# A change to a kernel

A Trainium2 kernel in Tile. Each change is traced through the code before it is run; then its result is given, and at the end why.

## The inputs

From the reference program:

~~~python
D_MODEL = 1024
BATCH = 1
SEQ = 512
DEPTH = 1
DEC_BATCH = 8
DEC_SEQ = 8
PAST_LEN = 4096
PAGE_SIZE = 128
M_HEADS = 4
M_HEAD_DIM = 128
M_WIDTH = M_HEADS * M_HEAD_DIM
M_CONV = 4
M_CHUNK = 64
R_HEADS = 8
R_HEAD_DIM = 64
R_WIDTH = R_HEADS * R_HEAD_DIM
R_DECAY_LORA = 64
R_A_LORA = 64
R_GATE_LORA = 128
R_COLS = 3 * R_WIDTH + R_DECAY_LORA + R_A_LORA + R_GATE_LORA
D_FF = 2816
F_CONV = 3
PLE_DIM = 256
EPS = 1e-6
GN_EPS = 64e-5
M_QK = 0
M_V = 2 * M_WIDTH
M_O = 3 * M_WIDTH
M_I = 4 * M_WIDTH
M_F = M_I + M_HEADS
M_END = M_F + M_HEADS
R_START = M_END
R_END = R_START + R_COLS
G_START = R_END
N_IN = G_START + 2 * D_MODEL
RC_R = 0
RC_K = R_WIDTH
RC_V = 2 * R_WIDTH
RC_W = 3 * R_WIDTH
RC_A = RC_W + R_DECAY_LORA
RC_G = RC_A + R_A_LORA
kernel_name = "mlstm_rwkv7_gated_hybrid_step"
_first_inputs = setup_inputs
_narrow_inputs = setup_inputs
~~~

The reference program's inputs, by name, type and shape:

~~~text
x_prompt: float32 [1, 512, 1024]
x_sample: float32 [8, 8, 1024]
state_mlstm_conv: float32 [1, 8, 3, 1024]
state_mlstm_C: float32 [1, 8, 4, 128, 128]
state_mlstm_n: float32 [1, 8, 4, 128]
state_mlstm_m: float32 [1, 8, 4]
state_rwkv_shift: float32 [1, 8, 1792]
state_rwkv_S: float32 [1, 8, 8, 64, 64]
state_ffn_conv: float32 [1, 8, 2, 2816]
p_prompt: float32 [1, 1, 512, 256]
p_sample: float32 [1, 8, 8, 256]
norm1_g: float32 [1, 1024]
w_in: float32 [1, 1024, 5896]
m_conv_w: float32 [1, 4, 1024]
m_conv_b: float32 [1, 1024]
m_i_bias: float32 [1, 4]
m_f_bias: float32 [1, 4]
m_norm_g: float32 [1, 512]
w_branch_m: float32 [1, 512, 1024]
r_mix: float32 [1, 1792]
r_w0: float32 [1, 512]
r_w2: float32 [1, 64, 512]
r_a0: float32 [1, 512]
r_a2: float32 [1, 64, 512]
r_g2: float32 [1, 128, 512]
r_kk: float32 [1, 512]
r_ka: float32 [1, 512]
r_rk: float32 [1, 8, 64]
r_ln_g: float32 [1, 512]
r_ln_b: float32 [1, 512]
w_branch_r: float32 [1, 512, 1024]
w_out: float32 [1, 1024, 1024]
norm2_g: float32 [1, 1024]
f_up: float32 [1, 1024, 5632]
f_conv_w: float32 [1, 3, 2816]
f_conv_b: float32 [1, 2816]
f_down: float32 [1, 2816, 1024]
ple_norm_g: float32 [1, 1024]
ple_gate_w: float32 [1, 1024, 1024]
ple_proj: float32 [1, 256, 1024]
final_norm_g: float32 [1024]
~~~

## The kernel

This version passes the check below. Parts that the changes do not touch are left out, as marked.

~~~python
import math
import numpy as np
import concourse.bass as bass
from concourse import mybir
F32 = mybir.dt.float32
F32R = mybir.dt.float32r
AF = mybir.ActivationFunctionType
ALU = mybir.AluOpType
AX = mybir.AxisListType
PSUM = bass.MemoryType.PSUM
DRAM = bass.MemoryType.DRAM
P = 128
D = 1024
TP = 512
NB = 8
TS = 8
T = TP + NB * TS
HF = T // 2
KD = D // P
NFF = 22
RT = 14
EPS = 1e-6
GN_EPS = 64e-5
KSC = 128.0 ** -0.5
DEC = math.exp(-0.5)
PLAN = ("r0 m0 g0 g1 g2 r1 m1 g3 g4 g5 r2 m2 g6 g7 g8 m3 r3 g9 g10 g11 g12 g13 g14 g15").split()
VEC = {}
# ... lines 28 to 35 left out
NV = _n
CST = {}
# ... lines 38 to 42 left out
NC_ = _n
def constants():
    c = np.zeros((P, NC_), np.float32)
    def put(name, a):
        c[:a.shape[0], CST[name]:CST[name] + a.shape[1]] = a
# ... lines 48 to 71 left out
def build(tc, nc, I, O):
    from contextlib import ExitStack
    V, S, G, TE, SY = nc.vector, nc.scalar, nc.gpsimd, nc.tensor, nc.sync
    st0 = ExitStack()
    def pool(stack, name, bufs=1, space=None, **kw):
        if space is not None:
            kw["space"] = space
        return stack.enter_context(tc.tile_pool(name=name, bufs=bufs, **kw))
    with st0:
        cp = pool(st0, "const")
        wp = pool(st0, "wts")
        ps = pool(st0, "ps", space=PSUM)
        dr = pool(st0, "dram", space=DRAM)
        def bank(tag="m", name="pm"):
            return ps.tile([P, 512], F32, tag=tag, name=name, bufs=4)
        vec = cp.tile([P, NV], F32, name="vec")
        cst = cp.tile([P, NC_], F32, name="cst")
        def vcol(name, k=0, rows=P):
            return vec[0:rows, VEC[name] + k:VEC[name] + k + 1]
        def cc(name, w=P, rows=P, off=0):
            a = CST[name] + off
            return cst[0:rows, a:a + w]
        ident = cc("ident")
        ones = cc("ones")
        def wload(src, nk, m=P):
            wr = wp.tile([P, 4, P], F32, tag="wr", name="wr", bufs=4)
            wh = wp.tile([P, 4, P], F32R, tag="wh", name="wh", bufs=3)
            wl = wp.tile([P, 4, P], F32R, tag="wl", name="wl", bufs=3)
            SY.dma_start(wr[:, 0:nk, 0:m], src)
            S.copy(wh[:, 0:nk, 0:m], wr[:, 0:nk, 0:m])
            V.tensor_tensor(wl[:, 0:nk, 0:m], wr[:, 0:nk, 0:m], wh[:, 0:nk, 0:m], ALU.subtract)
            return wh, wl
        def mm3(pss, wh, wl, j, m, xh, xl, start, stop):
            for hf in range(2):
                TE.matmul(pss[hf][0:m, 0:HF], wh[:, j, 0:m], xh[:, hf * HF:(hf + 1) * HF], start=start, stop=False)
            for hf in range(2):
                TE.matmul(pss[hf][0:m, 0:HF], wh[:, j, 0:m], xl[:, hf * HF:(hf + 1) * HF], start=False, stop=False)
            for hf in range(2):
                TE.matmul(pss[hf][0:m, 0:HF], wl[:, j, 0:m], xh[:, hf * HF:(hf + 1) * HF], start=False, stop=stop)
        def dense(src, xs, m=P):
            pss = [bank("d", "pd") for _ in range(2)]
            n = len(xs)
            for k0 in range(0, n, 4):
                nk = min(4, n - k0)
                wh, wl = wload(src[:, k0:k0 + nk, :], nk, m)
                for j in range(nk):
                    k = k0 + j
                    mm3(pss, wh, wl, j, m, xs[k][0], xs[k][1], k == 0, k == n - 1)
            return pss
        def split(pl, tag, src, bufs=1, scale=None):
            xh = pl.tile([P, T], F32R, tag=tag + "h", name=tag + "h", bufs=bufs)
            xl = pl.tile([P, T], F32R, tag=tag + "l", name=tag + "l", bufs=bufs)
            S.copy(xh, src)
            V.tensor_tensor(xl, src, xh, ALU.subtract)
            return xh, xl
        def token_blocks():
            return [(w, slice(w * P, (w + 1) * P), P) for w in range(4)] + [(4, slice(TP, T), 64)]
        nhalf = cp.tile([P, 1], F32, name="nhalf")
        G.memset(nhalf, -0.5)
        def inv_sqrt(t, n):
            G.tensor_tensor(t, t, nhalf[0:t.shape[0], :].to_broadcast([t.shape[0], n]), ALU.pow)
        def to_rows(pl, cols, g, tag):
            bc = pl.tile([P, 5, P], F32, tag=tag, name="bc")
            S.copy(bc.rearrange("p w (g x) -> p w g x", g=g), cols.unsqueeze(3).to_broadcast([P, 5, g, P // g]))
            a, b = bank(), bank()
            for w, c, n in token_blocks():
                o = a[:, c] if w < 4 else b[:, 0:64]
                TE.transpose(o, bc[0:n, w, :], ident[0:n, 0:n])
            return a, b
        def rms_scale(pl, sq_tiles):
            pm = bank()
            n = len(sq_tiles)
            cols = pl.tile([P, 5, 1], F32, tag="rsc", name="rsc")
            G.memset(cols, 1.0)
            for w, c, m in token_blocks():
                for i, sq in enumerate(sq_tiles):
                    TE.matmul(pm[0:m, w:w + 1], sq[:, c], ones[:, 0:1], start=i == 0, stop=i == n - 1)
            V.tensor_scalar(cols[:, 0:4, 0], pm[:, 0:4], 1.0 / D, EPS, ALU.mult, ALU.add)
            V.tensor_scalar(cols[0:64, 4, :], pm[0:64, 4:5], 1.0 / D, EPS, ALU.mult, ALU.add)
            inv_sqrt(cols[:, :, 0], 5)
            return to_rows(pl, cols, 1, "rsb")
        def scale_rows(out, x, g, rs):
            V.scalar_tensor_tensor(out[:, 0:TP], x[:, 0:TP], g, rs[0], ALU.mult, ALU.mult)
            V.scalar_tensor_tensor(out[:, TP:T], x[:, TP:T], g, rs[1][:, 0:64], ALU.mult, ALU.mult)
        def evac_pad(dst, pss, pre):
            S.copy(dst[:, pre:pre + HF], pss[0][:, 0:HF])
            S.copy(dst[:, pre + HF:pre + TP], pss[1][:, 0:TP - HF])
            d = dst[:, pre + TP:pre + TP + NB * (pre + TS)].rearrange("p (b x) -> p b x", b=NB)
            S.copy(d[:, :, pre:pre + TS], pss[1][:, TP - HF:HF].rearrange("p (b x) -> p b x", b=NB))
        def smp(t, pre):
            return t[:, pre + TP:pre + TP + NB * (pre + TS)].rearrange("p (b x) -> p b x", b=NB)
# ... lines 163 to 166 left out
        d_pp = [dr.tile([P, T], F32, name=f"d_pp{m}") for m in range(8)]
        d_th = [dr.tile([P, T], F32, name=f"d_th{m}") for m in range(16)]
        d_y = [dr.tile([P, T], F32, name=f"d_y{m}") for m in range(8)]
        def sum_squares(pl, xt):
            acc = pl.tile([P, T], F32, tag="acc", name="acc")
            for k in range(KD):
                if k == 0:
                    V.tensor_tensor(acc, xt[0], xt[0], ALU.mult)
                else:
                    sq = pl.tile([P, T], F32, tag="sq", name="sq", bufs=2)
                    S.activation(sq, xt[k], AF.Square)
                    V.tensor_tensor(acc, acc, sq, ALU.add)
            return acc
        with ExitStack() as stn:
# ... lines 181 to 183 left out
            for k in range(2):
                pt = npool.tile([P, T], F32, name=f"pe{k}")
                SY.dma_start(pt, I["pe"][k])
                pts.append(pt)
            xt = []
            for k in range(KD):
                t = npool.tile([P, T], F32, name=f"x{k}")
                SY.dma_start(t, I["x"][k])
                xt.append(t)
                if k == 0:
                    SY.dma_start(cst, I["cst"])
                    SY.dma_start(vec, I["vec"])
            for k in range(2):
                pes.append(split(npool, f"pes{k}", pts[k]))
            rs = rms_scale(npool, [sum_squares(npool, xt)])
            for k in range(KD):
                xn = npool.tile([P, T], F32, tag="xnf", name="xnf", bufs=2)
                scale_rows(xn, xt[k], vcol("norm1_g", k), rs)
                xs1.append(split(xpool, f"xa{k}", xn))
            for m in range(8):
                pss = dense(I["ple_proj"][m], pes)
                t = npool.tile([P, T], F32, tag="ppo", name="ppo", bufs=2)
# ... lines 206 to 210 left out
        rp = pool(stR, "rwkv")
        def zeroed(pl, shape, name, val=0.0, dt=F32):
            t = pl.tile(shape, dt, name=name)
            G.memset(t, val)
            return t
        stm = mp.tile([P, KD, 24], F32, name="stm")
        SY.dma_start(stm, I["st_mconv"])
        sts = rp.tile([P, RT, NB], F32, name="sts")
        SY.dma_start(sts, I["st_shift"])
        m0 = mp.tile([4, NB], F32, name="m0")
        SY.dma_start(m0, I["st_m"])
        o_mconv = mp.tile([P, KD, 27], F32, name="o_mconv")
        o_shift = rp.tile([P, RT, 9], F32, name="o_shift")
        dv = cp.tile([P, 64], F32, name="dv")
# ... lines 225 to 233 left out
        V.tensor_scalar(oka, vec[:, VEC["r_ka"]:VEC["r_ka"] + 4], -0.5, 1.0, ALU.mult, ALU.add)
        nkk_v = dv[:, 30:34]
        V.tensor_scalar(nkk_v, vec[:, VEC["r_kk"]:VEC["r_kk"] + 4], -1.0, None, ALU.mult)
        hng = dv[:, 34:38]
        V.tensor_scalar(hng, vec[:, VEC["m_norm_g"]:VEC["m_norm_g"] + 4], 0.5, None, ALU.mult)
        def r_tile(j, tag, bufs=1):
            pss = dense(I["w_in"][j], xs1)
            zr = rp.tile([P, 585], F32, tag="zr", name="zr", bufs=2)
# ... lines 242 to 247 left out
            tm = rp.tile([P, 584], F32, tag="zt", name="zt", bufs=1)
            S.activation(tm, zr[:, 1:585], AF.Copy, scale=omix[:, j:j + 1])
            xm = rp.tile([P, T], F32, tag=tag, name=tag, bufs=bufs)
# ... lines 251 to 260 left out
        rmask = rp.tile([P, T], F32, name="rmask")
# ... lines 262 to 264 left out
        NPP = 1
        QS = [zeroed(rp, [P, 2, 5, 64], f"QS_{i}") for i in range(NPP)]
        TS_ = [zeroed(rp, [P, 2, 4, 64], f"TS_{i}") for i in range(NPP)]
        WP = [zeroed(rp, [P, 592], f"WP_{i}", 1.0) for i in range(NPP)]
        YT = [zeroed(rp, [P, 5, P], f"YT_{i}") for i in range(NPP)]
        SD = [zeroed(rp, [P, P], f"SD_{i}") for i in range(2)]
        S0D = zeroed(rp, [P, NB, P], "S0D")
        def rwkv_pair(p):
            pb = p % NPP
            xr = r_tile(p, "xr")
            xk = r_tile(4 + p, "xk")
            xv = r_tile(8 + p, "xv")
            S0C = rp.tile([P, NB, 64], F32, tag="S0C", name="S0C")
            SY.dma_start(S0C, I["st_S"][p])
            for h in range(2):
                SY.dma_start(S0D[64 * h:64 * h + 64, :, 64 * h:64 * h + 64], I["st_S"][p, 64 * h:64 * h + 64])
            lw = rp.tile([P, P], F32, tag="lw", name="lw")
            SY.dma_start(lw, I["lora_wa"][:, p * P:(p + 1) * P])
            lg = rp.tile([P, P], F32, tag="lg", name="lg")
            SY.dma_start(lg, I["lora_g"][:, p * P:(p + 1) * P])
            def lora(w, rows, x, fn):
                for hf in range(2):
                    pm = bank()
                    TE.matmul(pm[:, 0:HF], w[rows, :], x[rows, hf * HF:(hf + 1) * HF], start=True, stop=True)
                    fn(pm[:, 0:HF], slice(hf * HF, (hf + 1) * HF))
            sp = rp.tile([P, T], F32, tag="t1", name="sp")
            lora(lw, slice(0, 64), xwa, lambda pm, c: S.activation(sp[:, c], pm, AF.Tanh, bias=hw0[:, p:p + 1], scale=0.5))
            V.tensor_scalar(sp, sp, 1.0, None, ALU.add)
            cs = rp.tile([P, T], F32, tag="t2", name="cs")
            V.tensor_tensor_scan(cs, rmask, sp, 0.0, ALU.mult, ALU.add)
            tha = rp.tile([P, T], F32, tag="t3", name="tha")
            lora(lw, slice(64, 128), xwa, lambda pm, c: S.activation(tha[:, c], pm, AF.Tanh, bias=ha0[:, p:p + 1], scale=0.5))
            W = WP[pb]
            Wp = W[:, 0:520].rearrange("p (c x) -> p c x", c=8)
            Ws = W[:, 520:592].rearrange("p (c x) -> p c x", c=8)
            sc = -0.5 * DEC
            S.activation(Wp[:, :, 1:65], cs[:, 0:TP].rearrange("p (c x) -> p c x", c=8), AF.Exp, scale=sc)
            S.activation(Ws[:, :, 1:9], cs[:, TP:T].rearrange("p (c x) -> p c x", c=8), AF.Exp, scale=sc)
            winv = rp.tile([P, T], F32, tag="t4", name="winv")
            S.activation(winv, cs, AF.Exp, scale=-sc)
            sq = rp.tile([P, T], F32, tag="t2", name="sq")
            S.activation(sq, xk, AF.Square, scale=vcol("r_kk", p))
            nkk = rp.tile([P, T], F32, tag="t5", name="nkk")
            pm = bank()
            kc = rp.tile([P, 5, 2], F32, tag="kc", name="kc")
            G.memset(kc, 1.0)
            for w, c, m in token_blocks():
                TE.matmul(pm[0:m, 2 * w:2 * w + 2], sq[:, c], cc("bones")[:, 0:128:64], start=True, stop=True)
            V.tensor_scalar(kc[:, 0:4, :], pm[:, 0:8].rearrange("p (w g) -> p w g", g=2), 1e-24, None, ALU.max)
            V.tensor_scalar(kc[0:64, 4, :], pm[0:64, 8:10], 1e-24, None, ALU.max)
            inv_sqrt(kc.rearrange("p w g -> p (w g)"), 10)
            scale_rows(nkk, xk, nkk_v[:, p:p + 1], to_rows(rp, kc, 2, "t2"))
            AR = rp.tile([P, 9 * P], F32, tag="AR", name="AR")
            BK = rp.tile([P, 9 * P], F32, tag="BK", name="BK")
            def slots(t, inner):
                a = t[:, 0:1024].rearrange("p (i s x) -> p i s x", i=4, s=4)
                return (a[:, :, 1:3, :] if inner else a[:, :, 0:4:3, :]), t[:, 1024 + 64 * inner:1024 + 64 * inner + 64]
            def pr(t):
                return t[:, 0:TP].rearrange("p (i s x) -> p i s x", i=4, s=2)
            def Wv(o):
                return W[:, 0:520].rearrange("p (i s x) -> p i s x", i=4, s=2)[:, :, :, o:o + 64], Ws[:, :, o:o + 8]
            def put(t, inner, a, b, bs=None):
                d, ds = slots(t, inner)
                V.tensor_tensor(d, pr(a), b if bs is not None else pr(b), ALU.mult)
                if bs is None:
                    V.tensor_tensor(ds, a[:, TP:T], b[:, TP:T], ALU.mult)
                else:
                    V.tensor_tensor(ds.rearrange("p (b x) -> p b x", b=NB), a[:, TP:T].rearrange("p (b x) -> p b x", b=NB), bs, ALU.mult)
            w1, w1s = Wv(1)
            w0, w0s = Wv(0)
            put(AR, 0, xr, w1, w1s)
            put(AR, 1, nkk, w0, w0s)
            na = rp.tile([P, T], F32, tag="t2", name="na")
            V.tensor_scalar(na, tha, -0.5, -0.5, ALU.mult, ALU.add)
            V.tensor_tensor(na, na, winv, ALU.mult)
            put(BK, 1, nkk, na)
            k2 = rp.tile([P, T], F32, tag="t1", name="k2")
            S.activation(k2, tha, AF.Identity, scale=hka[:, p:p + 1], bias=oka[:, p:p + 1])
            V.tensor_tensor(k2, k2, xk, ALU.mult)
            put(BK, 0, k2, winv)
            bon = rp.tile([P, T], F32, tag="bon", name="bon")
            V.scalar_tensor_tensor(bon, xr, vcol("r_rk", p), k2, ALU.mult, ALU.mult)
            for hf in range(2):
                c = slice(hf * HF, (hf + 1) * HF)
                pm = bank()
                TE.matmul(pm[:, 0:HF], cc("bones"), bon[:, c], start=True, stop=True)
                V.tensor_tensor(bon[:, c], pm[:, 0:HF], xv[:, c], ALU.mult)
            G0 = rp.tile([P, 2, 5, P], F32, tag="G0", name="G0")
            G1 = rp.tile([P, 2, 4, P], F32, tag="G1", name="G1")
            def gmat(out, h, c):
                r = slice(64 * h, 64 * h + 64)
                TE.matmul(out, BK[r, c * P:(c + 1) * P], AR[r, c * P:(c + 1) * P], start=True, stop=True)
            for par in range(2):
                for h in range(2):
                    pm = bank()
                    for i in range(4):
                        gmat(pm[:, i * P:(i + 1) * P], h, 2 * i + par)
                    Gd = (G0, G1)[par]
                    mk = cc(f"mk{par}").unsqueeze(1).to_broadcast([P, 4, P])
                    V.tensor_tensor(Gd[:, h, 0:4, :], pm.rearrange("p (i x) -> p i x", i=4), mk, ALU.mult)
            for h in range(2):
                pm = bank()
                gmat(pm[:, 0:P], h, 8)
                V.tensor_tensor(G0[:, h, 4, :], pm[:, 0:P], cc("mk2"), ALU.mult)
            sn = dr.tile([72, 256], F32, tag="sn", name="sn", bufs=2)
            sq_ = dr.tile([72, 256], F32, tag="sq", name="sqd", bufs=2)
            stt_ = dr.tile([72, 256], F32, tag="st", name="std", bufs=2)
            def view(t, par, blk):
                n, g0 = (10, 0) if par == 0 else (8, 40)
                return t[g0:g0 + 4 * n].rearrange("(g b) (s t) -> b s g t", b=4, s=16)[blk]
# ... lines 375 to 380 left out
            Nt = rp.tile([72, 16, 16], F32, tag="Z", name="Nt")
            SY.dma_start(Nt, sn.rearrange("q (s t) -> q s t", s=16))
            Qd = rp.tile([72, 16, 16], F32, tag="Qd", name="Qd")
            G.memset(Qd, 0.0)
            G.memset(Qd.rearrange("q s t -> q (s t)")[:, 0:256:17], 1.0)
            prd = rp.tile([72, 256], F32, tag="Z2", name="prd")
# ... lines 387 to 390 left out
            Td = rp.tile([72, 16, 16], F32, tag="Td", name="Td")
# ... lines 392 to 394 left out
            Q, TT = QS[pb], TS_[pb]
            X1 = rp.tile([P, 8, 64], F32, tag="Z2", name="X1")
# ... lines 397 to 416 left out
                    o = base + 32 * u
                    Gd = (G0, G1)[par]
                    G.tensor_copy(X1[o:o + 16].rearrange("p (h i) x -> p h i x", h=2)[:, :, :, 32 * u + 16:32 * u + 32],
                                  Gd[o:o + 16, :, 0:4, o + 16:o + 32])
            def each(fn):
                for n in range(8):
                    for par in range(2):
                        fn(n, n // 4, n % 4, par, 64 * (1 - par))
            pz = bank().rearrange("p (n x) -> p n x", n=8)
            each(lambda n, h, i, par, b: TE.matmul(pz[b:b + 64, n, :], X1[b:b + 64, n, :], TT[b:b + 64, h, i, :], start=True, stop=True))
            Z = rp.tile([P, 8, 64], F32, tag="Z", name="Z")
            S.copy(Z, pz)
            pq = bank().rearrange("p (n x) -> p n x", n=8)
            each(lambda n, h, i, par, b: TE.matmul(pq[b:b + 64, n, :], Z[b:b + 64, n, :], Q[b:b + 64, h, i, :], start=True, stop=True))
            pt = bank().rearrange("p (n x) -> p n x", n=16)
            each(lambda n, h, i, par, b: TE.matmul(pt[b:b + 32, n, :], Q[b:b + 32, h, i, 0:32], Z[b:b + 32, n, 0:32], start=True, stop=True))
            V.tensor_tensor(Q[:, :, 0:4, :], Q[:, :, 0:4, :], pq.rearrange("p (h i) x -> p h i x", h=2), ALU.add)
            for par in range(2):
                b = 64 * (1 - par)
                V.tensor_tensor(TT[b:b + 32, :, :, 0:32], TT[b:b + 32, :, :, 0:32],
                                pt[b:b + 32, 0:8, :].rearrange("p (h i) x -> p h i x", h=2), ALU.add)
            pz = bank().rearrange("p (n x) -> p n x", n=16)
            each(lambda n, h, i, par, b: TE.matmul(pz[b + 32:b + 64, n, :], (G0, G1)[par][b:b + 32, h, i, b + 32:b + 64],
                                                   TT[b:b + 32, h, i, 0:32], start=True, stop=True))
            Z2 = rp.tile([P, 8, 32], F32, tag="Z2", name="Z2")
            for par in range(2):
                b = 64 * (1 - par)
                S.copy(Z2[b + 32:b + 64], pz[b + 32:b + 64, 0:8, :])
            pq = bank().rearrange("p (n x) -> p n x", n=16)
            each(lambda n, h, i, par, b: TE.matmul(pq[b:b + 32, n, :], Z2[b + 32:b + 64, n, :], Q[b + 32:b + 64, h, i, 32:64], start=True, stop=True))
            for par in range(2):
                b = 64 * (1 - par)
                S.copy(Q[b:b + 32, :, 0:4, 32:64], pq[b:b + 32, 0:8, :].rearrange("p (h i) x -> p h i x", h=2))
            BT = rp.tile([P, 9, P], F32, tag="BT", name="BT")
            for c0 in (0, 4, 8):
                pm = bank()
                n = min(4, 9 - c0)
                for c in range(c0, c0 + n):
                    TE.transpose(pm[:, (c - c0) * P:(c - c0 + 1) * P], BK[:, c * P:(c + 1) * P], ident)
                S.copy(BT[:, c0:c0 + n, :], pm[:, 0:n * P].rearrange("p (c x) -> p c x", c=n))
            UV = rp.tile([P, 9, P], F32, tag="UV", name="UV")
            pm = bank()
            for w in range(4):
                TE.transpose(pm[:, w * P:(w + 1) * P], xv[:, w * P:(w + 1) * P], ident)
            pmv = pm.rearrange("p (w x) -> p w x", w=4)
            S.copy(UV[0:64, 0:8:2, :], pmv[0:64])
            S.copy(UV[64:128, 1:8:2, :], pmv[64:128])
            pm = bank()
            TE.transpose(pm[0:64, 0:P], xv[:, TP:T], ident)
            S.copy(UV[0:64, 8, :], pm[0:64, 0:P])
            Y = YT[pb]
            for c in range(9):
                par = c % 2
                i = c // 2
                Gd = (G0, G1)[par]
                hi = 64 * (1 - par)
                lo = 64 * par
                px = bank()[:, 0:P]
                if c == 8:
                    ARM = rp.tile([P, 1088], F32, tag="BK", name="ARM")
                    G.memset(ARM, 0.0)
                    av = ARM.rearrange("p (b x) -> p b x", b=NB)[:, :, 0:P].rearrange("p b (s x) -> p s b x", s=2)[:, :, :, 0:8]
                    V.tensor_copy(av, AR[:, 1024:1152].rearrange("p (s b x) -> p s b x", s=2, b=NB))
                    for b in range(NB):
                        TE.matmul(px, ARM[:, b * P:(b + 1) * P], S0D[:, b, :], start=b == 0, stop=b == NB - 1)
                elif c > 0:
                    TE.matmul(px, AR[:, c * P:(c + 1) * P], SD[c % 2], start=True, stop=True)
                Xs = rp.tile([P, P], F32, tag="Xs", name="Xs", bufs=2)
                for h in range(2):
                    f = slice(64 * h, 64 * h + 64)
                    TE.matmul(px[hi:hi + 64, f], Gd[lo:lo + 64, h, i, hi:hi + 64], UV[lo:lo + 64, c, f], start=c == 0, stop=True, skip_group_check=c > 0)
                xr_ = slice(hi, hi + 64) if c == 0 else slice(0, P)
                V.tensor_copy(Xs[xr_, :], px[xr_, :])
                pu = bank()[:, 0:P]
                for h in range(2):
                    f = slice(64 * h, 64 * h + 64)
                    TE.matmul(pu[hi:hi + 64, f], Q[hi:hi + 64, h, i, :], Xs[hi:hi + 64, f], start=True, stop=True)
                S.copy(UV[hi:hi + 64, c, :], pu[hi:hi + 64, :])
                py = bank()[:, 0:P]
                for h in range(2):
                    f = slice(64 * h, 64 * h + 64)
                    TE.matmul(py[lo:lo + 64, f], Gd[:, h, i, lo:lo + 64], UV[:, c, f], start=True, stop=True)
                if c == 0:
                    V.tensor_copy(Y[lo:lo + 64, i, :], py[lo:lo + 64, :])
                else:
                    V.tensor_tensor(Y[lo:lo + 64, i, :], py[lo:lo + 64, :], Xs[lo:lo + 64, :], ALU.add)
                if c < 8:
                    pS = bank()[:, 0:P]
                    TE.matmul(pS, BT[:, c, :], UV[:, c, :], start=True, stop=True)
                    if c == 7:
                        Sn = rp.tile([P, 64], F32, tag="So", name="So")
                    else:
                        Sn = SD[(c + 1) % 2]
                    wl = W[:, c * 65 + 64:c * 65 + 65]
                    if c > 0:
                        SW = rp.tile([P, P], F32, tag="SW", name="SW", bufs=2)
                        S.activation(SW, SD[c % 2], AF.Copy, scale=wl)
                    for h in range(2):
                        f = slice(64 * h, 64 * h + 64)
                        o = Sn[f, f] if c < 7 else Sn[f, :]
                        if c == 0:
                            V.tensor_scalar(o, pS[f, f], wl[f], None, ALU.mult)
                        else:
                            V.scalar_tensor_tensor(o, pS[f, f], wl[f], SW[f, f], ALU.mult, ALU.add)
                    if c == 7:
                        SY.dma_start(O["o_S_p"][p], Sn)
                else:
                    pS = bank()
                    for h in range(2):
                        f = slice(64 * h, 64 * h + 64)
                        UVM = rp.tile([P, NB, 64], F32, tag=f"t{4 + h}", name="UVM")
                        V.tensor_tensor(UVM, UV[:, 8, f].unsqueeze(1).to_broadcast([P, NB, 64]),
                                        cc("bmask", 8).unsqueeze(2).to_broadcast([P, NB, 64]), ALU.mult)
                        TE.matmul(pS[f, :], BT[:, 8, f], UVM, start=True, stop=True)
                    pv = pS.rearrange("p (b x) -> p b x", b=NB)
                    V.tensor_tensor(S0C, S0C, pv, ALU.add)
                    V.tensor_tensor(S0C, S0C, Ws[:, :, 8:9].to_broadcast([P, NB, 64]), ALU.mult)
                    SY.dma_start(O["o_S_s"][p], S0C)
            Yg = Y.rearrange("p w (h x) -> p (w h) x", h=2)
            s1 = rp.tile([P, 10], F32, tag="s1", name="s1")
# ... lines 537 to 539 left out
            yq = rp.tile([P, 10, 64], F32, tag="t3", name="yq")
            S.activation(yq, Yg, AF.Square)
            s2 = rp.tile([P, 10], F32, tag="s2", name="s2")
            V.tensor_reduce(s2, yq, AX.X, ALU.add)
            V.tensor_scalar(s2, s2, 1.0 / 64, GN_EPS, ALU.mult, ALU.add)
            inv_sqrt(s2, 10)
            V.tensor_tensor(Yg, Yg, s2.unsqueeze(2).to_broadcast([P, 10, 64]), ALU.mult)
            yc = rp.tile([P, T], F32, tag="yc", name="yc")
            pm = bank()
            for w in range(4):
                TE.transpose(pm[:, w * P:(w + 1) * P], Y[:, w, :], ident)
            S.activation(yc[:, 0:TP], pm, AF.Identity, scale=vcol("r_ln_g", p), bias=vcol("r_ln_b", p))
            pm = bank()
            TE.transpose(pm[:, 0:64], Y[0:64, 4, :], ident[0:64, 0:64])
            S.activation(yc[:, TP:T], pm[:, 0:64], AF.Identity, scale=vcol("r_ln_g", p), bias=vcol("r_ln_b", p))
            V.tensor_tensor(yc, yc, bon, ALU.add)
            lora(lg, slice(0, P), xgd, lambda pm, c: V.tensor_tensor(yc[:, c], pm, yc[:, c], ALU.mult))
            SY.dma_start(d_y[4 + p], yc)
        rowm = mp.tile([4, T], F32, tag="kt", name="rowm")
        G.memset(rowm, 1.0)
        G.memset(rowm[:, 0:1], 0.0)
        G.memset(rowm[:, TP:T].rearrange("p (b x) -> p b x", b=NB)[:, :, 0], 0.0)
        rown = mp.tile([4, T], F32, tag="hn", name="rown")
# ... lines 563 to 565 left out
        RQ = zeroed(mp, [P, T], "RQ")
        Mrow = mp.tile([4, T], F32, name="Mrow")
        colt = mp.tile([P, 5, 4, 4], F32, name="colt")
        s0b = mp.tile([P, 32], F32, name="s0b")
        V1 = [zeroed(mp, [P, 5, 129], f"V1_{i}", 1.0) for i in range(1)]
        def mlstm_rows():
            pss = dense(I["w_if"], xs1, 64)
            def row(name):
                return mp.tile([4, T], F32, tag=name, name=name)
            def srow(t):
                return t[:, TP:T].rearrange("p (b x) -> p b x", b=NB)
            li, xf, bc, t1, t2 = row("q"), row("k"), row("og"), row("zy"), row("zth")
            for hf in range(2):
                c = slice(hf * HF, (hf + 1) * HF)
# ... lines 580 to 583 left out
            S.activation(t1, t1, AF.Ln, bias=1.0)
            V.scalar_tensor_tensor(t2, xf, 0.0, t1, ALU.min, ALU.subtract)
            V.tensor_tensor_scan(bc, rowm, t2, 0.0, ALU.mult, ALU.add)
            a = RQ[0:4, :]
            V.tensor_tensor(a, li, bc, ALU.subtract)
# ... lines 589 to 591 left out
            V.tensor_tensor_scan(Mrow, rown, t1, 0.0, ALU.add, ALU.max)
            V.tensor_tensor(t2, bc, Mrow, ALU.add)
            S.activation(RQ[64:68, :], t2, AF.Exp, scale=-1.0)
            mo = mp.tile([4, 9], F32, name="mo")
            V.tensor_copy(mo[:, 0:1], t2[:, TP - 1:TP])
            V.tensor_copy(mo[:, 1:9], srow(t2)[:, :, TS - 1])
            SY.dma_start(O["o_m"], mo)
            m0b = m0.unsqueeze(2).to_broadcast([4, NB, TS])
# ... lines 600 to 606 left out
            s0 = mp.tile([4, NB], F32, name="s0")
            V.tensor_tensor(s0, m0, mT.rearrange("p b x -> p (b x)"), ALU.subtract)
            S.activation(s0, s0, AF.Exp)
            s0x = mp.tile([4, 4, NB], F32, name="s0x")
# ... lines 611 to 625 left out
        def qk_tile(j, tag):
            pss = dense(I["w_in"][RT + j], xs1)
            z = mp.tile([P, 603], F32, tag="zq", name="zq", bufs=2)
# ... lines 629 to 634 left out
            y = mp.tile([P, 600], F32, tag="zy", name="zy", bufs=1)
            def w(i):
                return vcol("m_conv_w", 8 * i + j)
# ... lines 638 to 640 left out
            th = mp.tile([P, 600], F32, tag="zth", name="zth", bufs=1)
            S.activation(th, y, AF.Tanh, scale=0.5)
            o = mp.tile([P, T], F32, tag=tag, name=tag, bufs=1)
            V.scalar_tensor_tensor(o[:, 0:TP], th[:, 0:TP], 1.0, y[:, 0:TP], ALU.add, ALU.mult)
            def sv(t):
                return t[:, TP:600].rearrange("p (b x) -> p b x", b=NB)[:, :, 3:11]
            def sv2(t):
                return t[:, TP:600].rearrange("p (b x) -> p b x", b=NB)
# ... lines 649 to 651 left out
        def mlstm_head(h):
# ... lines 653 to 655 left out
            v = mp.tile([P, T], F32, tag="zy", name="v", bufs=1)
            for hf in range(2):
                S.copy(v[:, hf * HF:(hf + 1) * HF], pss[hf][:, 0:HF])
            Vt = V1[0]
            pm = bank()
            for w in range(4):
                TE.transpose(pm[:, w * P:(w + 1) * P], v[:, w * P:(w + 1) * P], ident)
            S.copy(Vt[:, 0:4, 0:P], pm.rearrange("p (w x) -> p w x", w=4))
            pm = bank()
            TE.transpose(pm[0:64, 0:P], v[:, TP:T], ident)
            S.copy(Vt[0:64, 4, 0:P], pm[0:64, 0:P])
            C0 = mp.tile([P, NB, 129], F32, tag="C0", name="C0")
            SY.dma_start(C0, I["st_C"][h])
            pss = dense(I["w_in"][RT + 12 + h], xs1)
            og = mp.tile([P, T], F32, tag="og", name="og", bufs=1)
# ... lines 671 to 673 left out
            TE.matmul(pM, cc("sel", P, 4, P * h), Mrow[:, 0:TP], start=True, stop=True)
            Pj = []
            Eall = mp.tile([P, 1280], F32, tag="E", name="E")
            for j in range(4):
                n = TP - j * P
                pS = bank()
                TE.matmul(pS[:, 0:n], k[:, j * P:(j + 1) * P], q[:, j * P:TP], start=True, stop=True)
                E = Eall[:, P * (4 * j - j * (j - 1) // 2):P * (4 * j - j * (j - 1) // 2) + n]
                S.activation(E, pM[:, j * P:TP], AF.Exp, scale=-1.0, bias=colt[:, j, 0, h:h + 1])
                G.affine_select(E[:, 0:P], E[:, 0:P], [[1, P]], ALU.is_ge, 0.0, base=0, channel_multiplier=-1)
                V.scalar_tensor_tensor(E, pS[:, 0:n], 0.25 * KSC, E, ALU.mult, ALU.mult)
                Pj.append(E)
            pM = bank()
            TE.matmul(pM[0:64, 0:64], cc("sel", 64, 4, P * h), Mrow[:, TP:T], start=True, stop=True)
            pS = bank()
            TE.matmul(pS[0:64, 0:64], k[:, TP:T], q[:, TP:T], start=True, stop=True)
            Es = mp.tile([64, 64], F32, tag="Es", name="Es")
            V.tensor_tensor(Es, pM[0:64, 0:64], cc("msmp", 64, 64), ALU.add)
            S.activation(Es, Es, AF.Exp, scale=-1.0, bias=colt[0:64, 4, 0, h:h + 1])
            V.scalar_tensor_tensor(Es, pS[0:64, 0:64], 0.25 * KSC, Es, ALU.mult, ALU.mult)
            pn = [bank(), bank()]
            outs = []
            for i in range(4):
                o = pn[i // 2][:, (i % 2) * 129:(i % 2) * 129 + 129]
                for j in range(i + 1):
                    TE.matmul(o, Pj[j][:, (i - j) * P:(i - j + 1) * P], Vt[:, j, :], start=j == 0, stop=j == i)
                outs.append(o)
            pi = bank()
            QM = mp.tile([P, NB * 72], F32, tag="hn", name="QM")
            G.memset(QM, 0.0)
            G.tensor_copy(QM.rearrange("p (b x) -> p b x", b=NB)[:, :, 0:8], q[:, TP:T].rearrange("p (b x) -> p b x", b=NB))
            for b in range(NB):
                TE.matmul(pi[0:64, 0:129], QM[:, b * 64:b * 64 + 64], C0[:, b, :], start=b == 0, stop=b == NB - 1)
            hs = mp.tile([64, 129], F32, tag="hs", name="hs")
            S.activation(hs, pi[0:64, 0:129], AF.Copy, scale=colt[0:64, 4, 1, h:h + 1])
            pI = bank()
            TE.matmul(pI[0:64, 0:129], Es, Vt[0:64, 4, :], start=True, stop=True)
            V.tensor_tensor(hs, hs, pI[0:64, 0:129], ALU.add)
            outs.append(hs)
            hn = mp.tile([P, 5, P], F32, tag="hn", name="hn")
            st6 = mp.tile([P, 5, 6], F32, tag="st6", name="st6")
            mv = mp.tile([P, 5, 2], F32, tag="mv", name="mv")
            r = mp.tile([P, 5], F32, tag="hr", name="hr")
            sc = mp.tile([P, 5], F32, tag="hsc", name="hsc")
            for i in range(5):
                n = P if i < 4 else 64
                V.bn_stats(st6[0:n, i, :], outs[i][:, 0:P])
                V.bn_aggr(mv[0:n, i, :], st6[0:n, i, :])
                S.activation(r[0:n, i:i + 1], outs[i][:, 128:129], AF.Abs)
            for rows, i0, i1 in ((slice(0, P), 0, 4), (slice(0, 64), 4, 5)):
                rr, ss = r[rows, i0:i1], sc[rows, i0:i1]
# ... lines 725 to 732 left out
            for i in range(5):
                n = P if i < 4 else 64
                S.activation(hn[0:n, i, :], outs[i][:, 0:P], AF.Identity, scale=sc[0:n, i:i + 1], bias=r[0:n, i:i + 1])
            pm = bank()
            for w in range(4):
# ... lines 738 to 744 left out
            kt = mp.tile([P, 5, P], F32, tag="kt", name="kt")
# ... lines 746 to 754 left out
            for j in range(4):
                TE.matmul(pc[:, 0:129], kt[:, j, :], Vt[:, j, :], start=j == 0, stop=j == 3)
            co = mp.tile([P, 129], F32, tag="co", name="co")
            S.copy(co, pc[:, 0:129])
            SY.dma_start(O["o_C_p"][h], co)
            VM = mp.tile([64, NB, 129], F32, tag="E", name="VM")
            V.tensor_tensor(VM, Vt[0:64, 4, :].unsqueeze(1).to_broadcast([64, NB, 129]),
                            cc("bmask", 8, 64).unsqueeze(2).to_broadcast([64, NB, 129]), ALU.mult)
            V.tensor_tensor(C0, C0, s0b[:, 8 * h:8 * h + 8].unsqueeze(2).to_broadcast([P, NB, 129]), ALU.mult)
# ... lines 764 to 769 left out
        def gate(i):
            pss = dense(I["w_in"][RT + 16 + 8 * (i % 2) + i // 2], xs1)
            th = mp.tile([P, T], F32, tag="gst", name="gst", bufs=2)
            for hf in range(2):
                S.activation(th[:, hf * HF:(hf + 1) * HF], pss[hf][:, 0:HF], AF.Tanh, scale=0.5)
            SY.dma_start(d_th[i], th)
# ... lines 776 to 783 left out
        with ExitStack() as stG:
            gp = pool(stG, "gates", reuse_waits="tile")
            ys = []
            for k in range(8):
                y = gp.tile([P, T], F32, tag="yin", name="yin", bufs=2)
                SY.dma_start(y, d_y[k])
                ys.append(split(gp, f"y{k}", y))
            hmx, yrx = ys[0:4], ys[4:8]
            for m in range(8):
                acc = []
                for ab, xs in ((0, hmx), (1, yrx)):
                    pss = dense(I["w_br"][m, :, 4 * ab:4 * ab + 4, :], xs)
                    th = gp.tile([P, T], F32, tag="th", name="th", bufs=4)
                    SY.dma_start(th, d_th[2 * m + ab])
                    for hf in range(2):
                        c = slice(hf * HF, (hf + 1) * HF)
                        V.scalar_tensor_tensor(th[:, c], th[:, c], 1.0, pss[hf][:, 0:HF], ALU.add, ALU.mult)
                    acc.append(th)
                V.tensor_tensor(acc[0], acc[0], acc[1], ALU.add)
                xh = mg_pool.tile([P, T], F32R, name=f"mgh{m}")
                xl = mg_pool.tile([P, T], F32R, name=f"mgl{m}")
                S.activation(xh, acc[0], AF.Copy, scale=0.5)
                V.scalar_tensor_tensor(xl, acc[0], 0.5, xh, ALU.mult, ALU.subtract)
                mgs.append((xh, xl))
        stA.close()
        stF = ExitStack()
        rpool = pool(stF, "res", reuse_waits="tile")
        x1 = []
        def norm_split(xt, gname, tag):
            rs = rms_scale(fp, [sum_squares(fp, xt)])
            r = []
            for k in range(KD):
                xn = fp.tile([P, T], F32, tag="sq", name="xnf", bufs=2)
                scale_rows(xn, xt[k], vcol(gname, k), rs)
                r.append(split(xn_pool, f"xb{k}", xn))
            return r
        for m in range(8):
            x = rpool.tile([P, T], F32, name=f"res{m}")
            SY.dma_start(x, I["x"][m])
            pss = dense(I["w_out"][m], mgs)
            for hf in range(2):
                c = slice(hf * HF, (hf + 1) * HF)
                V.tensor_tensor(x[:, c], x[:, c], pss[hf][:, 0:HF], ALU.add)
            x1.append(x)
        stx.close()
        xn_pool = pool(stF, "xn2", reuse_waits="tile")
        fp = pool(stF, "ffn", reuse_waits="tile")
        xs2 = norm_split(x1, "norm2_g", "xb")
        stf = fp.tile([P, NFF, 16], F32, name="stf")
        SY.dma_start(stf, I["st_fconv"])
        o_f = fp.tile([P, NFF, 18], F32, name="o_f")
        def up(j):
            pss = dense(I["f_up"][j], xs2)
            u = fp.tile([P, 594], F32, tag="u", name="u", bufs=2)
# ... lines 838 to 843 left out
            y = fp.tile([P, 592], F32, tag="y", name="y", bufs=2)
            def w(i):
                return vcol("f_conv_w", NFF * i + j)
# ... lines 847 to 851 left out
            ac = fp.tile([P, T], F32, tag="ac", name="ac", bufs=2)
# ... lines 853 to 867 left out
        for m in range(8):
            pss = dense(I["ple_gate"][m], xs3)
            th = fp.tile([P, T], F32, tag="ac", name="gth", bufs=2)
            for hf in range(2):
                S.activation(th[:, hf * HF:(hf + 1) * HF], pss[hf][:, 0:HF], AF.Tanh, scale=0.5)
            pp = fp.tile([P, T], F32, tag="pp", name="pp", bufs=3)
# ... lines 874 to 877 left out
        for k in range(KD):
            scale_rows(x1[k], x1[k], vcol("final_norm_g", k), rs)
            SY.dma_start(O["o_y"][k], x1[k])
        stF.close()
OUTS = {
# ... lines 883 to 885 left out
def pack(i):
    f = np.float32
    a = {k: np.asarray(v) for k, v in i.items()}
    def cm(p, s, n):
        t = np.concatenate([p.reshape(TP, n), s.reshape(NB * TS, n)], 0).T
        return np.ascontiguousarray(t.reshape(n // P, P, T))
    def wpk(w):
        k, m = w.shape
        return np.ascontiguousarray(w.reshape(k // P, P, m // P, P).transpose(2, 1, 0, 3))
# ... lines 895 to 924 left out
    C = a["state_mlstm_C"][0].transpose(1, 2, 0, 3)
    n = a["state_mlstm_n"][0].transpose(1, 2, 0)[..., None]
    o["st_C"] = np.ascontiguousarray(np.concatenate([C, n], -1))
    S = a["state_rwkv_S"][0].reshape(NB, 4, 2, 64, 64)
# ... lines 929 to 934 left out
    def conv(t, n, w):
        t = t.transpose(1, 0, 2).reshape(n, 1 + NB, w).transpose(1, 2, 0)
        return np.ascontiguousarray(t[0:1][None]), np.ascontiguousarray(t[1:][None])
# ... lines 938 to 951 left out
def kernel(**inputs):
    import concourse.bacc as _bacc
    import concourse.tile as _tile
    from concourse.bass_utils import run_bass_kernel_spmd as _run
    arrays = pack(inputs)
    nc = _bacc.Bacc("TRN2", target_bir_lowering=False, num_devices=1)
    I = {k: nc.dram_tensor("i_" + k, v.shape, F32, kind="ExternalInput").ap() for k, v in arrays.items()}
    O = {k: nc.dram_tensor(k, s, F32, kind="ExternalOutput").ap() for k, s in OUTS.items()}
    with _tile.TileContext(nc) as tc:
        build(tc, nc, I, O)
    r = _run(nc, [{"i_" + k: v for k, v in arrays.items()}], core_ids=[0])
    return unpack({k: r.results[0][k] for k in OUTS})
~~~

## The check

Each version is built for the chip and then run in the instruction-level simulator with its race detector on. The run must end, and the outputs must be finite and agree with the reference within bounds. A version can fail by a data race, a semaphore race, a deadlock, NaN or inf, wrong values, a read of memory that it has not written, or a refusal by the build. The simulator fills memory that was never written with NaN and refuses most reads of bytes that still belong to an earlier tile. Tile gives a tile its slot at its first write; tiles of one tag take their slots in the order in which the code first writes them, while other ready work may be reordered; a deadlock over slots is found when the kernel is built. The race detector takes semaphore waits and drains, with what follows from them, as order. Queue order serves between TensorE's matmuls and transposes, except in the row-tile case below; on another engine it does not order a compute instruction's write after an earlier compute instruction's read, whatever the distance. It also counts as data races, when nothing orders them, two engines on one PSUM bank and 32-partition quadrant, reads included; two matmuls from different row tiles of one tiling mode into one bank and quadrant; and two Pool instructions in which different Q7 cores both read or both write the same 16 partitions, the cores being counted from each operand's start partition. A wait on an engine's compute instruction covers its earlier compute instructions. Most reads of SBUF or PSUM bytes last written under another tensor's name are refused, padding included.

## Change 1, to the kernel above

~~~diff
--- before.py
+++ after.py
@@ -82,8 +82,9 @@
         wp = pool(st0, "wts")
         ps = pool(st0, "ps", space=PSUM)
         dr = pool(st0, "dram", space=DRAM)
+        nbufs = {"d": 4, "r": 2, "m": 2}
         def bank(tag="m", name="pm"):
-            return ps.tile([P, 512], F32, tag=tag, name=name, bufs=4)
+            return ps.tile([P, 512], F32, tag=tag, name=name, bufs=nbufs[tag])
         vec = cp.tile([P, NV], F32, name="vec")
         cst = cp.tile([P, NC_], F32, name="cst")
         def vcol(name, k=0, rows=P):
@@ -130,10 +131,10 @@
         G.memset(nhalf, -0.5)
         def inv_sqrt(t, n):
             G.tensor_tensor(t, t, nhalf[0:t.shape[0], :].to_broadcast([t.shape[0], n]), ALU.pow)
-        def to_rows(pl, cols, g, tag):
+        def to_rows(pl, cols, g, tag, pt="m"):
             bc = pl.tile([P, 5, P], F32, tag=tag, name="bc")
             S.copy(bc.rearrange("p w (g x) -> p w g x", g=g), cols.unsqueeze(3).to_broadcast([P, 5, g, P // g]))
-            a, b = bank(), bank()
+            a, b = bank(pt), bank(pt)
             for w, c, n in token_blocks():
                 o = a[:, c] if w < 4 else b[:, 0:64]
                 TE.transpose(o, bc[0:n, w, :], ident[0:n, 0:n])
@@ -284,7 +285,7 @@
             SY.dma_start(lg, I["lora_g"][:, p * P:(p + 1) * P])
             def lora(w, rows, x, fn):
                 for hf in range(2):
-                    pm = bank()
+                    pm = bank("r")
                     TE.matmul(pm[:, 0:HF], w[rows, :], x[rows, hf * HF:(hf + 1) * HF], start=True, stop=True)
                     fn(pm[:, 0:HF], slice(hf * HF, (hf + 1) * HF))
             sp = rp.tile([P, T], F32, tag="t1", name="sp")
@@ -305,7 +306,7 @@
             sq = rp.tile([P, T], F32, tag="t2", name="sq")
             S.activation(sq, xk, AF.Square, scale=vcol("r_kk", p))
             nkk = rp.tile([P, T], F32, tag="t5", name="nkk")
-            pm = bank()
+            pm = bank("r")
             kc = rp.tile([P, 5, 2], F32, tag="kc", name="kc")
             G.memset(kc, 1.0)
             for w, c, m in token_blocks():
@@ -313,7 +314,7 @@
             V.tensor_scalar(kc[:, 0:4, :], pm[:, 0:8].rearrange("p (w g) -> p w g", g=2), 1e-24, None, ALU.max)
             V.tensor_scalar(kc[0:64, 4, :], pm[0:64, 8:10], 1e-24, None, ALU.max)
             inv_sqrt(kc.rearrange("p w g -> p (w g)"), 10)
-            scale_rows(nkk, xk, nkk_v[:, p:p + 1], to_rows(rp, kc, 2, "t2"))
+            scale_rows(nkk, xk, nkk_v[:, p:p + 1], to_rows(rp, kc, 2, "t2", "r"))
             AR = rp.tile([P, 9 * P], F32, tag="AR", name="AR")
             BK = rp.tile([P, 9 * P], F32, tag="BK", name="BK")
             def slots(t, inner):
@@ -346,7 +347,7 @@
             V.scalar_tensor_tensor(bon, xr, vcol("r_rk", p), k2, ALU.mult, ALU.mult)
             for hf in range(2):
                 c = slice(hf * HF, (hf + 1) * HF)
-                pm = bank()
+                pm = bank("r")
                 TE.matmul(pm[:, 0:HF], cc("bones"), bon[:, c], start=True, stop=True)
                 V.tensor_tensor(bon[:, c], pm[:, 0:HF], xv[:, c], ALU.mult)
             G0 = rp.tile([P, 2, 5, P], F32, tag="G0", name="G0")
@@ -356,14 +357,14 @@
                 TE.matmul(out, BK[r, c * P:(c + 1) * P], AR[r, c * P:(c + 1) * P], start=True, stop=True)
             for par in range(2):
                 for h in range(2):
-                    pm = bank()
+                    pm = bank("r")
                     for i in range(4):
                         gmat(pm[:, i * P:(i + 1) * P], h, 2 * i + par)
                     Gd = (G0, G1)[par]
                     mk = cc(f"mk{par}").unsqueeze(1).to_broadcast([P, 4, P])
                     V.tensor_tensor(Gd[:, h, 0:4, :], pm.rearrange("p (i x) -> p i x", i=4), mk, ALU.mult)
             for h in range(2):
-                pm = bank()
+                pm = bank("r")
                 gmat(pm[:, 0:P], h, 8)
                 V.tensor_tensor(G0[:, h, 4, :], pm[:, 0:P], cc("mk2"), ALU.mult)
             sn = dr.tile([72, 256], F32, tag="sn", name="sn", bufs=2)
@@ -422,46 +423,46 @@
                 for n in range(8):
                     for par in range(2):
                         fn(n, n // 4, n % 4, par, 64 * (1 - par))
-            pz = bank().rearrange("p (n x) -> p n x", n=8)
+            pz = bank("r").rearrange("p (n x) -> p n x", n=8)
             each(lambda n, h, i, par, b: TE.matmul(pz[b:b + 64, n, :], X1[b:b + 64, n, :], TT[b:b + 64, h, i, :], start=True, stop=True))
             Z = rp.tile([P, 8, 64], F32, tag="Z", name="Z")
             S.copy(Z, pz)
-            pq = bank().rearrange("p (n x) -> p n x", n=8)
+            pq = bank("r").rearrange("p (n x) -> p n x", n=8)
             each(lambda n, h, i, par, b: TE.matmul(pq[b:b + 64, n, :], Z[b:b + 64, n, :], Q[b:b + 64, h, i, :], start=True, stop=True))
-            pt = bank().rearrange("p (n x) -> p n x", n=16)
+            pt = bank("r").rearrange("p (n x) -> p n x", n=16)
             each(lambda n, h, i, par, b: TE.matmul(pt[b:b + 32, n, :], Q[b:b + 32, h, i, 0:32], Z[b:b + 32, n, 0:32], start=True, stop=True))
             V.tensor_tensor(Q[:, :, 0:4, :], Q[:, :, 0:4, :], pq.rearrange("p (h i) x -> p h i x", h=2), ALU.add)
             for par in range(2):
                 b = 64 * (1 - par)
                 V.tensor_tensor(TT[b:b + 32, :, :, 0:32], TT[b:b + 32, :, :, 0:32],
                                 pt[b:b + 32, 0:8, :].rearrange("p (h i) x -> p h i x", h=2), ALU.add)
-            pz = bank().rearrange("p (n x) -> p n x", n=16)
+            pz = bank("r").rearrange("p (n x) -> p n x", n=16)
             each(lambda n, h, i, par, b: TE.matmul(pz[b + 32:b + 64, n, :], (G0, G1)[par][b:b + 32, h, i, b + 32:b + 64],
                                                    TT[b:b + 32, h, i, 0:32], start=True, stop=True))
             Z2 = rp.tile([P, 8, 32], F32, tag="Z2", name="Z2")
             for par in range(2):
                 b = 64 * (1 - par)
                 S.copy(Z2[b + 32:b + 64], pz[b + 32:b + 64, 0:8, :])
-            pq = bank().rearrange("p (n x) -> p n x", n=16)
+            pq = bank("r").rearrange("p (n x) -> p n x", n=16)
             each(lambda n, h, i, par, b: TE.matmul(pq[b:b + 32, n, :], Z2[b + 32:b + 64, n, :], Q[b + 32:b + 64, h, i, 32:64], start=True, stop=True))
             for par in range(2):
                 b = 64 * (1 - par)
                 S.copy(Q[b:b + 32, :, 0:4, 32:64], pq[b:b + 32, 0:8, :].rearrange("p (h i) x -> p h i x", h=2))
             BT = rp.tile([P, 9, P], F32, tag="BT", name="BT")
             for c0 in (0, 4, 8):
-                pm = bank()
+                pm = bank("r")
                 n = min(4, 9 - c0)
                 for c in range(c0, c0 + n):
                     TE.transpose(pm[:, (c - c0) * P:(c - c0 + 1) * P], BK[:, c * P:(c + 1) * P], ident)
                 S.copy(BT[:, c0:c0 + n, :], pm[:, 0:n * P].rearrange("p (c x) -> p c x", c=n))
             UV = rp.tile([P, 9, P], F32, tag="UV", name="UV")
-            pm = bank()
+            pm = bank("r")
             for w in range(4):
                 TE.transpose(pm[:, w * P:(w + 1) * P], xv[:, w * P:(w + 1) * P], ident)
             pmv = pm.rearrange("p (w x) -> p w x", w=4)
             S.copy(UV[0:64, 0:8:2, :], pmv[0:64])
             S.copy(UV[64:128, 1:8:2, :], pmv[64:128])
-            pm = bank()
+            pm = bank("r")
             TE.transpose(pm[0:64, 0:P], xv[:, TP:T], ident)
             S.copy(UV[0:64, 8, :], pm[0:64, 0:P])
             Y = YT[pb]
@@ -471,7 +472,7 @@
                 Gd = (G0, G1)[par]
                 hi = 64 * (1 - par)
                 lo = 64 * par
-                px = bank()[:, 0:P]
+                px = bank("r")[:, 0:P]
                 if c == 8:
                     ARM = rp.tile([P, 1088], F32, tag="BK", name="ARM")
                     G.memset(ARM, 0.0)
@@ -487,12 +488,12 @@
                     TE.matmul(px[hi:hi + 64, f], Gd[lo:lo + 64, h, i, hi:hi + 64], UV[lo:lo + 64, c, f], start=c == 0, stop=True, skip_group_check=c > 0)
                 xr_ = slice(hi, hi + 64) if c == 0 else slice(0, P)
                 V.tensor_copy(Xs[xr_, :], px[xr_, :])
-                pu = bank()[:, 0:P]
+                pu = bank("r")[:, 0:P]
                 for h in range(2):
                     f = slice(64 * h, 64 * h + 64)
                     TE.matmul(pu[hi:hi + 64, f], Q[hi:hi + 64, h, i, :], Xs[hi:hi + 64, f], start=True, stop=True)
                 S.copy(UV[hi:hi + 64, c, :], pu[hi:hi + 64, :])
-                py = bank()[:, 0:P]
+                py = bank("r")[:, 0:P]
                 for h in range(2):
                     f = slice(64 * h, 64 * h + 64)
                     TE.matmul(py[lo:lo + 64, f], Gd[:, h, i, lo:lo + 64], UV[:, c, f], start=True, stop=True)
@@ -501,7 +502,7 @@
                 else:
                     V.tensor_tensor(Y[lo:lo + 64, i, :], py[lo:lo + 64, :], Xs[lo:lo + 64, :], ALU.add)
                 if c < 8:
-                    pS = bank()[:, 0:P]
+                    pS = bank("r")[:, 0:P]
                     TE.matmul(pS, BT[:, c, :], UV[:, c, :], start=True, stop=True)
                     if c == 7:
                         Sn = rp.tile([P, 64], F32, tag="So", name="So")
@@ -521,7 +522,7 @@
                     if c == 7:
                         SY.dma_start(O["o_S_p"][p], Sn)
                 else:
-                    pS = bank()
+                    pS = bank("r")
                     for h in range(2):
                         f = slice(64 * h, 64 * h + 64)
                         UVM = rp.tile([P, NB, 64], F32, tag=f"t{4 + h}", name="UVM")
@@ -545,11 +546,11 @@
             inv_sqrt(s2, 10)
             V.tensor_tensor(Yg, Yg, s2.unsqueeze(2).to_broadcast([P, 10, 64]), ALU.mult)
             yc = rp.tile([P, T], F32, tag="yc", name="yc")
-            pm = bank()
+            pm = bank("r")
             for w in range(4):
                 TE.transpose(pm[:, w * P:(w + 1) * P], Y[:, w, :], ident)
             S.activation(yc[:, 0:TP], pm, AF.Identity, scale=vcol("r_ln_g", p), bias=vcol("r_ln_b", p))
-            pm = bank()
+            pm = bank("r")
             TE.transpose(pm[:, 0:64], Y[0:64, 4, :], ident[0:64, 0:64])
             S.activation(yc[:, TP:T], pm[:, 0:64], AF.Identity, scale=vcol("r_ln_g", p), bias=vcol("r_ln_b", p))
             V.tensor_tensor(yc, yc, bon, ALU.add)
~~~

### Trace

1. The hunks in order:
 - Hunk 1: adds `nbufs = {"d": 4, "r": 2, "m": 2}`; `bank` takes its count by tag. PSUM tags d, r, m.
 - Hunk 2: `to_rows` gains `pt="m"`; its `a`, `b` come from that tag.
 - Hunk 3: `lora`'s `pm` moves to "r".
 - Hunks 4 and 5: the `kc` norm `pm` and the `to_rows` call for `nkk` move to "r".
 - Hunks 6 and 7: the `bon` banks and the `gmat` banks (4 and 2) move to "r".
 - Hunk 8: both `pz`, both `pq`, `pt`, the `BT` banks and the two `xv` transpose banks move to "r".
 - Hunks 9 to 12: `px`, `pu`, `py` and both `pS` in the chunk loop move to "r".
 - Hunk 13: the two `yc` transpose banks move to "r".
 - No shape, index or operand of an instruction changes. `mlstm_head`, `mlstm_rows` and `rms_scale` keep `bank()`, now with 2 slots where there were 4.

2. PSUM space. Each `[P, 512]` F32 tile is 2048 bytes per partition, one bank. Before: d 4 + m 4 = 8. After: 4 + 2 + 2 = 8. The Trainium skill's page "PSUM — Partial Sum Buffer" gives 8 banks per partition, so the pool fits exactly. `dense` calls `bank("d", "pd")`, and "d" is a key of `nbufs`.

3. Tag "r", front of `rwkv_pair`. `lora` writes one bank and `fn` reads it, for hf = 0 and 1: one slot live per trip. The `kc` bank is last read by `V.tensor_scalar(kc[0:64, 4, :], pm[0:64, 8:10], ...)`. Then `a, b = bank(pt), bank(pt)` needs two slots. Does `a` or `b` need something that `kc`'s bank blocks? The transposes read `bc`, which follows `inv_sqrt`, which follows those two reads, so the `kc` bank can be freed first. Both are then read by `scale_rows`, needing no third bank. The `bon` and `gmat` banks are each written, then read by one Vector instruction. Two slots serve.

4. Tag "r", the inverse. First `pz` is freed by `S.copy(Z, pz)`. `pq` is then filled, and `pt` is filled while `pq` is still unread: two slots live. `V.tensor_tensor(Q..., pq..., ALU.add)` has to follow the `pt` matmuls because they read `Q[b:b + 32, h, i, 0:32]`, but `pt` already has the second slot. The next `pz` needs one of these, and the adds reading `pq` and `pt` need nothing from it. No cycle there. The second `pz` is freed by the copies to `Z2` before the second `pq` needs its data. Lines 397 to 416 are left out and are not guessed at.

5. Tag "r", the chunk loop. At c = 0: `px` is read by `V.tensor_copy(Xs...)`, `pu` by `S.copy(UV...)`, `py` by the write of `Y`, `pS` by the two scalings into `Sn`. At c = 4 the order is the same, with `py` and `pS` at most live together. At c = 8 the ARM group fills `px` over eight matmuls and is read once, and `pS` takes both halves before `V.tensor_tensor(S0C, S0C, pv, ALU.add)`. Each reader depends only on earlier banks, so two slots suffice throughout. The `yc` banks are also used one at a time.

6. Tag "m", `rms_scale`. `pm` is read into `cols`, then `to_rows` takes `a` and `b` with the default "m". The transposes depend on `cols`, so `pm` is already read and can be released. At most two are live, which closes this place.

7. Tag "m", first half of `mlstm_head`. The allocation of the first `pM` is left out (lines 671 to 673); its use is printed. `pM` stays live over j = 0..3, read by `S.activation(E, pM[:, j * P:TP], ...)`. Each trip adds `pS = bank()`, read by `V.scalar_tensor_tensor(E, pS[:, 0:n], ...)`. At j = 1, `pS` needs the slot of j = 0, which its Vector read frees; that read needs only `pM`, already filled. The last trip is the same. The sample part uses one `pM` and one `pS`: two slots, and both are read into `Es`. This passes with two.

8. Tag "m", second half. `pn = [bank(), bank()]`. For i = 0 and 1 the matmuls write `pn[0]` at columns 0:129 and 129:258; for i = 2 and 3 they write `pn[1]`. Both slots of "m" are then taken. Who reads them last? `outs` holds the four views, read by `V.bn_stats(st6[0:n, i, :], outs[i][:, 0:P])`, by `S.activation(r[0:n, i:i + 1], outs[i][:, 128:129], AF.Abs)`, and finally by `S.activation(hn[0:n, i, :], outs[i][:, 0:P], AF.Identity, ...)`. Neither slot is free until the `hn` activations for i = 0, 1 or i = 2, 3 have run.

9. Between them stands `pi = bank()`, first written by `TE.matmul(pi[0:64, 0:129], QM[:, b * 64:b * 64 + 64], C0[:, b, :], start=b == 0, ...)`. It is a third live tile of a two-slot tag. Could other ready work be reordered so that `pn[0]` drains first? The `bn_stats` for i = 0..3 do not read `pi`. The `hn` activations, though, write `hn = mp.tile([P, 5, P], F32, tag="hn", name="hn")`, and `QM = mp.tile([P, NB * 72], F32, tag="hn", name="QM")` shares that tag. `QM` is written first, by `G.memset(QM, 0.0)`, and is read by all eight `pi` matmuls, b = 0..7.

10. The count of tag "hn": neither tile gives `bufs`, and the helper's default is `bufs=1`. The line that makes `mp` is among those left out, so a different pool count cannot be excluded; helper default 1 is what is printed. With one slot the ring is:
 - `pi`'s first matmul waits for a slot of "m", held by `pn[0]` and `pn[1]`.
 - `pn[0]` and `pn[1]` are released after the `hn` activations.
 - `hn`'s first write waits for the slot of `QM`.
 - `QM` is released after the `pi` matmuls.
 Tiles of one tag are first written in code order, so `hn` cannot go before `QM`. In the earlier version `pi` was the third of four slots and `pI` the fourth, so the ring was open.

11. Could `pi` be placed before `pn[1]`? Tag "m" is first written in code order too: `pn[0]`, `pn[1]`, `pi`. No reordering helps. The ring exists in the first `mlstm_head` call, and `PLAN` contains `m0` to `m3`. Should `mp` have more "hn" slots, the readers of `pn[0..1]` for i < 4 might drain ahead of `pi`, though lines 725 to 732 between are left out.

12. Remaining places: `pc` and the later `pm` in `mlstm_head` come after the ring and cannot undo it. The mix of tags gives separate banks, so no new shared bank and quadrant between engines appears. No new read of unwritten bytes appears, and numbers would be unchanged if the schedule existed.

13. Weighing: the space is exact, and "r" holds with two slots everywhere printed. The one fault is the four-way wait among `pn`, `hn`, `QM` and `pi`, certain on every schedule with a one-slot "hn" tag, and it is met when the kernel is built, before any simulation. The forecast is a slot deadlock.

Verdict before the run: it deadlocks (chance of passing: 4 in 100).

### Result

The version deadlocked.

~~~text
DeadlockException: Deadlock detected!
Tile C0_3150 (needed by I-3151, InstDMACopy from kernel.py::669) is waiting for a slot of tag 'C0' (without tag= or offset=, a tile's tag is its name) of pool 'mlstm' (bufs=1); all of that tag's slots are held by C0_1746.
Tile pm_1856 (needed by I-1860, InstMatmult from kernel.py::707) is waiting for a slot of tag 'm' of pool 'ps' (bufs=2); all of that tag's slots are held by pm_1844, pm_1845.
Tile hn_1873 (needed by I-1909, InstActivation from kernel.py::736) is waiting for a slot of tag 'hn' (without tag= or offset=, a tile's tag is its name) of pool 'mlstm' (bufs=1); all of that tag's slots are held by QM_1857.
Tile zr_3770 (needed by I-3771, InstMemset from kernel.py::243) is waiting for a slot of tag 'zr' (without tag= or offset=, a tile's tag is its name) of pool 'rwkv' (bufs=2); all of that tag's slots are held by zr_3620, zr_3695.
Tile kc_5664 (needed by I-5665, InstMemset from kernel.py::311) is waiting for a slot of tag 'kc' (without tag= or offset=, a tile's tag is its name) of pool 'rwkv' (bufs=1); all of that tag's slots are held by kc_3816.
Tile v_3138 (needed by I-3139, InstTensorCopy from kernel.py::659) is waiting for a slot of tag 'zy' of pool 'mlstm' (bufs=1); all of that tag's slots are held by zy_3066.
Tile zq_5024 (needed by I-5025, InstMemset from kernel.py::630) is waiting for a slot of tag 'zq' (without tag= or offset=, a tile's tag is its name) of pool 'mlstm' (bufs=2); all of that tag's slots are held by zq_4382, zq_4462.
Tile k_3073 (needed by I-3074, InstTensorScalarPtr from kernel.py::645) is waiting for a slot of tag 'k' (without tag= or offset=, a tile's tag is its name) of pool 'mlstm' (bufs=1); all of that tag's slots are held by k_1669.
Tile pd_3360 (needed by I-3368, InstMatmult from kernel.py::107) is waiting for a slot of tag 'd' of pool 'ps' (bufs=4); all of that tag's slots are held by pd_3076, pd_3077, pd_3152, pd_3153.
[cut]
~~~

## Trying a fix

Step 10 found this ring, in the first head: `pm_1844` and `pm_1845` are `pn`, `pm_1856` is `pi`, and `hn_1873` waits for `QM_1857`; the printed message is cut. Repair: finish `pi` and `pI` before `pn`, since `pI` would also be a third live "m" bank.

~~~diff
--- before.py
+++ after.py
@@ -693,11 +693,4 @@
             S.activation(Es, Es, AF.Exp, scale=-1.0, bias=colt[0:64, 4, 0, h:h + 1])
             V.scalar_tensor_tensor(Es, pS[0:64, 0:64], 0.25 * KSC, Es, ALU.mult, ALU.mult)
-            pn = [bank(), bank()]
-            outs = []
-            for i in range(4):
-                o = pn[i // 2][:, (i % 2) * 129:(i % 2) * 129 + 129]
-                for j in range(i + 1):
-                    TE.matmul(o, Pj[j][:, (i - j) * P:(i - j + 1) * P], Vt[:, j, :], start=j == 0, stop=j == i)
-                outs.append(o)
             pi = bank()
             QM = mp.tile([P, NB * 72], F32, tag="hn", name="QM")
@@ -711,4 +704,11 @@
             TE.matmul(pI[0:64, 0:129], Es, Vt[0:64, 4, :], start=True, stop=True)
             V.tensor_tensor(hs, hs, pI[0:64, 0:129], ALU.add)
+            pn = [bank(), bank()]
+            outs = []
+            for i in range(4):
+                o = pn[i // 2][:, (i % 2) * 129:(i % 2) * 129 + 129]
+                for j in range(i + 1):
+                    TE.matmul(o, Pj[j][:, (i - j) * P:(i - j + 1) * P], Vt[:, j, :], start=j == 0, stop=j == i)
+                outs.append(o)
             outs.append(hs)
             hn = mp.tile([P, 5, P], F32, tag="hn", name="hn")
~~~

`pi` is read into `hs` before `pI` is needed, and `pI` before `pn` takes both "m" slots. `QM` is then free before `hn` is written, with nothing waiting on `pn`. Counts stay at 4, 2 and 2, and no operand changes. The risk lies in left-out lines, such as those before and after `pc`, where three "m" banks could be live; their printed uses suggest one or two. A pass is likely. Chance of passing: 87 in 100.

The patched version passed the check.

The run confirms that the moved block breaks the ring and that no second fault was hidden behind it; the patched version was not run on a chip. The patch cures the fault and keeps every count and tag of the change. It orders the `pn` matmuls after the `pi` group, since `pn[0]` now waits for the slot of `pi`. The forecast's count for the left-out lines was a guess.

## Why change 1 failed

Tiles of one tag are first written in code order, and a slot is free again only after the last use of its tile. A first write that finds all slots held only waits, as long as the last uses of one of the tiles that hold them can still run; it deadlocks when all of them depend, through any chain of waits, on the tile that is waiting. Before the change, 4 slots of "m" left `pi` and `pI` a slot each beside the two of `pn`, so `QM` could finish whatever `hn` waited for.

On a chip. The build stops while the instructions are being ordered, so no program exists and nothing reaches a chip.

The trace in hindsight. Steps 8 to 11 decided it and hold: the message confirms the two slot waits, and the reads that link them are in the printed code. Recounted, the 4 + 2 + 2 = 8 banks and the three live tiles for two "m" slots stand. Step 10 took one slot for tag "hn" from the helper's default because the line making `mp` is left out; the message settles it with pool 'mlstm' (bufs=1). Step 4 left lines 397 to 416 open, and step 7 the first `pM`; the patched version keeps the same slot counts and passed, so neither deadlocks there.

To carry over. When a change lowers the slot count of a tag, count the tiles of that tag still in use at each first write. Where they hold all its slots, follow what their last uses wait for, including the slots of other tags such as the one shared by `QM` and `hn`; it is a deadlock when every one of those tiles has a chain that leads back to the waiting tile.
